# A change to a kernel

A Trainium2 kernel in raw Bass. Each change is traced through the code before it is run; then its result is given, and at the end why.

## The inputs

From the reference program:

~~~python
D_MODEL = 2048
BATCH = 1
SEQ = 256
DEPTH = 2
CHUNK = 64
EPS = 1e-6
N_BRANCH = 3
BRANCH_WIDTH = D_MODEL // 2
S5_WIDTH = BRANCH_WIDTH
S5_GROUP = 16
S5_GROUPS = S5_WIDTH // S5_GROUP
S5_STATE = 64
S5_BLOCK = 128
SSD_INNER = BRANCH_WIDTH
SSD_HEAD_DIM = 64
SSD_HEADS = SSD_INNER // SSD_HEAD_DIM
SSD_GROUPS = 2
SSD_STATE = 128
SSD_CONV = 4
SSD_CONV_DIM = SSD_INNER + 2 * SSD_GROUPS * SSD_STATE
ATT_HEAD_DIM = 64
ATT_HEADS = BRANCH_WIDTH // ATT_HEAD_DIM
ATT_KV_HEADS = 4
ATT_REP = ATT_HEADS // ATT_KV_HEADS
ATT_WIDTH = ATT_HEADS * ATT_HEAD_DIM
ATT_KV_WIDTH = ATT_KV_HEADS * ATT_HEAD_DIM
WINDOW = 128
WINDOW_CHUNKS = WINDOW // CHUNK
ROT_DIM = ATT_HEAD_DIM // 4
ROPE_THETA = 500000.0
IN_SIZES = (S5_WIDTH, S5_WIDTH, SSD_INNER, SSD_CONV_DIM, SSD_HEADS,
            ATT_WIDTH, ATT_KV_WIDTH, ATT_KV_WIDTH, ATT_WIDTH, N_BRANCH * D_MODEL)
D_IN = sum(IN_SIZES)
kernel_name = "hybrid_s5_ssd_swa_gated_trunk"
~~~

The reference program's inputs, by name, type and shape:

~~~text
x: float32 [1, 256, 2048]
norm_w: float32 [2, 2048]
w_in: float32 [2, 2048, 13328]
s5_a_re: float32 [2, 64, 64]
s5_a_im: float32 [2, 64, 64]
s5_b_re: float32 [2, 64, 64, 16]
s5_b_im: float32 [2, 64, 64, 16]
s5_c_re: float32 [2, 64, 16, 64]
s5_c_im: float32 [2, 64, 16, 64]
s5_d: float32 [2, 1024]
s5_log_dt: float32 [2, 64]
s5_w_glu: float32 [2, 1024, 1024]
s5_b_glu: float32 [2, 1024]
ssd_conv_w: float32 [2, 4, 1536]
ssd_conv_b: float32 [2, 1536]
ssd_dt_bias: float32 [2, 16]
ssd_a_log: float32 [2, 16]
ssd_d: float32 [2, 16]
ssd_norm_w: float32 [2, 1024]
att_q_norm: float32 [2, 64]
att_k_norm: float32 [2, 64]
att_sinks: float32 [2, 16]
w_branch: float32 [2, 3, 1024, 2048]
w_out: float32 [2, 2048, 2048]
~~~

## The kernel

This version passes the check below. Parts that the changes do not touch are left out, as marked.

~~~python
import math
from contextlib import ExitStack
import numpy as np
import concourse.bass as bass
from concourse import mybir
F32 = mybir.dt.float32
F32R = mybir.dt.float32r
ALU = mybir.AluOpType
ACT = mybir.ActivationFunctionType
AX = mybir.AxisListType
P = 128
D_MODEL, TOK, DEPTH = 2048, 256, 2
# ... lines 13 to 19 left out
EPS = 1e-6
PAIR = 2048
# ... lines 22 to 28 stand in the diff
U, SG, Z, XS, Q, AG, BC = 0, 8, 16, 24, 32, 40, 48
NSLOT = 52
# ... lines 31 to 38 left out
CC = {}
# ... lines 40 to 52 left out
def constants():
    c = np.zeros((P, NCC), np.float32)
    k = np.arange(P)
    def put(name, a):
        at, w = CC[name]
# ... lines 58 to 91 left out
class Steps:
    def __init__(self, sem, names):
        self.sem, self.names, self.seen = sem, names, []
    def mark(self, ins, name):
        self.seen.append(name)
        ins.then_inc(self.sem, 1)
        return ins
# ... lines 99 to 103 left out
def program(nc, x, norm_w, params, consts, bdense, stream, xs_out, order):
    with ExitStack() as ctx:
        def sem(name):
            return ctx.enter_context(nc.semaphore(name))
        base = (nc.sbuf_base + 31) // 32 * 32
        top = [base]
        def at(name, shape, dt, offset):
            return nc.alloc_sbuf_tensor_at(name, shape, dt, offset=offset)
        def sb(name, shape, dt=F32):
            n = 4
            for d in shape[1:]:
                n *= d
# ... lines 116 to 124 stand in the diff
        proj = sb("proj", [P, NSLOT, TOK])
        ys = at("ys", [P, NSLOT, TOK], F32R, o_proj)
        cst = sb("cst", [P, NCC])
        par = sb("par", [P, NPP])
        nw = sb("nw", [P, DEPTH + 1, KT])
        kt = sb("kt", [P, 2, TOK])
        vt = sb("vt", [P, 2, TOK])
        rstd = sb("rstd", [P, TOK])
# ... lines 133 to 137 left out
        turn_hi = sb("turn_hi", [P, ST], F32R)
# ... lines 139 to 146 stand in the diff
        tA = sb("tA", [P, TOK])
# ... lines 148 to 176 left out
        end = top[0]
        w0 = [work]
        def al(name, shape, dt=F32):
            n = 4
            for d in shape[1:]:
# ... lines 182 to 188 stand in the diff
        wdt_hi = al("wdt_hi", [P, KT, 16], F32R)
# ... lines 190 to 194 left out
        w0[0] = work
        x_old = al("x_old", [P, KT, TOK])
        w0[0] = work
# ... lines 198 to 207 left out
        mm = ctx.enter_context(nc.psum_tensor("mm", [P, 2, 512], F32))
        bs = ctx.enter_context(nc.psum_tensor("bs", [P, 512], F32))
        by = ctx.enter_context(nc.psum_tensor("by", [P, 512], F32))
        b4 = ctx.enter_context(nc.psum_tensor("b4", [P, 512], F32))
        b5 = ctx.enter_context(nc.psum_tensor("b5", [P, 512], F32))
        b6 = ctx.enter_context(nc.psum_tensor("b6", [P, 512], F32))
# ... lines 214 to 219 left out
        landed = [sem(f"landed{i}") for i in range(RAW)]
        hi_done = sem("hi_done")
        lo_done = sem("lo_done")
        pair_done = sem("pair_done")
        in_read = sem("in_read")
# ... lines 225 to 239 left out
        x_new = sem("x_new")
# ... lines 241 to 243 left out
        x_out = sem("x_out")
# ... lines 245 to 248 left out
                s = Steps(sem({"P": "pe", "V": "vec", "A": "act", "G": "pool"}[e] + {"L": "_layer", "M": "_mix", "S": "_s5"}[kind]),
                          None if order is None else order[kind + e])
                steps[kind + e] = s
        LP, LV, LA, LG = (steps["L" + e] for e in "PVAG")
# ... lines 253 to 260 left out
        class Where:
# ... lines 262 to 275 left out
            def wait(self, s, name, back=0):
                self.e.wait_ge(s.sem, self.b[s] + (s.place(name) - back * s.n))
            def settle(self):
                self.e.sem_inc(passed, 1)
        block = ctx.enter_context(nc.Block())
        @block.sync
        def _(e):
            for q in range(4):
                e.dma_start(proj[:, 4 * q:4 * q + 4, :], x[:, 4 * q:4 * q + 4, :]).then_inc(x_in[q], 16)
                if q == 0:
                    e.dma_start(nw[:, 0:DEPTH, :], norm_w).then_inc(nw_in, 16)
            for j in range(RAW):
                e.dma_start(raw[:, j, :], stream[j]).then_inc(landed[j], 16)
            e.dma_start(cst[:], consts).then_inc(const_in, 16)
# ... lines 290 to 315 stand in the diff
                W.settle()
                W.layer(L)
                nb = e.snap(L * N_LAYER + N_BR)
                for n in range(N_GROUP):
                    load(nb, 2 * n)
                    load(nb, 2 * n + 1)
                    for g in (0, 1) if n == 0 else (n + 1,) if n < N_GROUP - 1 else ():
# ... lines 323 to 331 stand in the diff
        @block.gpsimd
        def _(e):
            W = Where(e)
            for s in (LG, MG, SGp):
                e.sem_inc(s.sem, 2 * s.n)
            e.sem_inc(x_out, 64)
            e.sem_inc(x_sum, 1)
            def sum_squares(first, tile, known):
                e.wait_ge(x_sq, first)
                e.wait_ge(x_sum, first)
                W.settle()
                e.tensor_tensor(ssum[:], ssum[:], tile, ALU.add).then_inc(x_sum, 1)
            e.memset(nw[:, DEPTH, :], 1.0).then_inc(nw_pad, 1)
            e.memset(ssum[:], 0.0).then_inc(x_sum, 1)
            for m in range(KT):
                e.wait_ge(x_sq, m + 1)
                e.wait_ge(x_sum, m + 2)
                e.tensor_tensor(ssum[:], ssum[:], proj[:, 16 + m, :], ALU.add).then_inc(x_sum, 1)
            def s5_tile(L, I, more, between):
                W.s5(L, I, more)
                i = I + more
                W.wait(SGp, "end", 1)
# ... lines 354 to 356 left out
                def turns(j):
# ... lines 358 to 362 left out
                    if j == 2 and more:
                        W.wait(MG, "end")
# ... lines 365 to 389 left out
                for g in range(2):
                    rows = slice(64 * g, 64 * g + 64)
                    for r, nm in enumerate(("c_re", "c_im")):
                        W.wait(SGp, "bz1" if (g, r) == (0, 0) else f"cz{g}0" if r else "cz01")
                        SGp.mark(e.tensor_copy(cz[rows, :, r, 16 * g:16 * g + 16],
                                               par[rows, bass.ds(i * 64 + PP[nm][0], 64)].rearrange("p (j h) -> p j h", j=4)),
# ... lines 396 to 398 left out
                W.settle()
                SGp.mark(e.tensor_copy(cur5[:, 12:16], s5p[:, 0, bass.ds(I * 4 + more * 4, 4)]), "decay")
                SGp.mark(e.tensor_copy(cur5[:, 16:17], par[:, bass.ds(i + PP["s5_d"][0], 1)]), "d")
                between()
                turns(2)
                turns(3)
# ... lines 405 to 411 stand in the diff
                W.wait(LV, "prep_end")
                W.wait(LA, "prep_end")
                W.wait(LP, "k_rot")
                W.settle()
                LG.mark(e.memset(cz[:], 0.0), "cz0")
                W.wait(LG, "cz0")
                W.settle()
# ... lines 419 to 423 left out
                with e.Fori(0, 4) as I:
                    def parameters(c):
                        W.tile(L, I, c)
                        i = I * 2 + c
                        W.wait(MV, "end", 2)
                        W.wait(MA, "end", 2)
                        W.wait(MG, "end", 1)
                        W.s5(L, I, 4)
                        W.wait(SGp, "end", 0 if c else 1)
# ... lines 433 to 457 left out
                        MG.mark(e.tensor_copy(cc[:, 29:30], cc[:, 27:28]), "end")
# ... lines 459 to 463 left out
                e.wait_ge(pair_done, e.snap(L * N_LAYER + N_BR + SPLIT))
                e.wait_ge(x_copied, 16)
                e.wait_ge(x_out, e.snap((L + 1) * 64))
# ... lines 467 to 480 left out
        def _(e):
# ... lines 482 to 486 left out
                e.sem_inc(s, 16)
# ... lines 488 to 498 stand in the diff
                return e.snap(L * N_LAYER + I * g + off), e.snap((L * (N_LAYER // RAW) + I * (g // RAW) + (off // RAW + 1)) * 16)
# ... lines 500 to 504 left out
            for m in range(KT):
# ... lines 506 to 513 stand in the diff
                for q in range(4):
                    e.wait_ge(x_w, e.snap(L * 16 + (4 * q + 4)))
                    LA.mark(e.activation(h_hi[:, 4 * q:4 * q + 4, :], proj[:, 32 + 4 * q:36 + 4 * q, :], ACT.Copy), f"xhi{q}")
# ... lines 517 to 523 stand in the diff
                        LA.mark(e.activation(sd[:, 6, 0:16], PR("a_log", 0, 16), ACT.Exp), "exp_a")
                        LA.mark(e.activation(wdt_hi[:], PR("w_dt", 0, KT * 16).rearrange("p (k c) -> p k c", k=KT), ACT.Copy), "wdt_hi")
                        LA.mark(e.activation(bgh[:], PR("b_glu", 0, BT), ACT.Copy, scale=0.5), "bgh")
# ... lines 527 to 535 left out
                    if n == 6:
                        W.wait(LV, "k_raw")
# ... lines 538 to 550 left out
                def sines(j):
                    W.wait(SGp, f"frac{j}")
                    W.wait(SV, f"q2_{j + 2}" if j < 2 else f"q2_{j - 2}", 1 if j < 2 else 0)
                    SA.mark(e.activation(tab[:, j % 2, 1, :], frac[:, j % 2, :], ACT.Sin, scale=TWO_PI), f"sin{j}")
# ... lines 555 to 557 left out
                    SA.mark(e.activation(tab[:, j % 2, 0, :], zabs[:], ACT.Sin, scale=-TWO_PI, bias=C("half_pi")), f"cos{j}")
                def gelu_square():
                    W.wait(SV, "y5")
                    SA.mark(e.activation(t5[:], y5[:], ACT.Square), "y5sq")
# ... lines 562 to 572 stand in the diff
                        if s == 2:
# ... lines 574 to 579 left out
                with e.Fori(0, 4) as I:
                    nb = start(L, N_GATE, I, 12)
# ... lines 582 to 584 left out
                    def gate(g, tok):
                        if tok == 0:
                            e.wait_ge(gate_sum, gb + (g + 1))
                        else:
                            e.wait_ge(pair_done, nb[0] + (QUAD * g + QUAD + SPLIT))
                        e.wait_ge(spilled[tok], sb0 + 16 * g)
                        e.activation(gt[:, tok, :], mm[:, tok, :], ACT.Tanh, scale=rhalf[:, tok:tok + 1]).then_inc(gated, 1)
                    for c in range(2):
# ... lines 593 to 618 left out
                        def pt_out(h):
                            W.wait(MP, f"A2_{h}")
                            W.wait(MP, f"A3_{h}", 1)
                            MA.mark(e.activation(pt[:, h], b5[:, 0:384], ACT.Copy), f"pt{h}")
                        for t in range(6):
# ... lines 624 to 627 left out
                                pt_out(1)
# ... lines 629 to 635 stand in the diff
                            if t == 4:
# ... lines 637 to 670 left out
                W.wait(MV, "end")
                W.wait(MP, "A3_1")
                W.wait(SGp, "end")
                for tok in range(2):
                    e.wait_ge(spilled[tok], e.snap((L + 1) * N_GROUP * 16 + 16))
                nb = start(L, N_SG)
                def sg_tanh(j):
                    if j >= 2:
                        W.wait(LV, f"sg_b{j - 2}")
                    W.wait(LV, "sg_out")
                    LA.mark(e.activation(tsg[:, j % 2], proj[:, SG + 2 * j:SG + 2 * j + 2, :], ACT.Tanh, scale=0.5), f"sg_t{j}")
                def ssd_hi(q):
                    W.wait(LV, f"ssd_w{q}")
                    LA.mark(e.activation(ys[:, XS + 2 * q:XS + 2 * q + 2, :], proj[:, Z + 2 * q:Z + 2 * q + 2, :], ACT.Copy), f"ssd_hi{q}")
                def glu_hi(j):
# ... lines 686 to 692 stand in the diff
                        q = n - 1
                        if q >= 2:
                            W.wait(LP, f"ssd_ss{q - 2}")
                        LA.mark(e.activation(ssq[:, q % 2, :], proj[:, Z + 2 * q:Z + 2 * q + 2, :].rearrange("p a b -> p (a b)"),
# ... lines 697 to 703 left out
                    if n >= 8:
                        j = n - 8
                        e.wait_ge(pair_done, nb[0] + (n + 3))
# ... lines 707 to 721 left out
                def merge_hi(B):
                    for half in range(2):
                        W.wait(LP, f"turn{B}{half}")
                        LA.mark(e.activation(h_hi[:, 4 * B + 2 * half:4 * B + 2 * half + 2, :],
# ... lines 726 to 739 stand in the diff
                    e.dma_start(xs_out[L + 1][:, bass.ds(I * 4, 4), :], proj[:, bass.ds(I * 4, 4), :]).then_inc(x_out, 16)
        @block.vector
        def _(e):
            W = Where(e)
            for s in (LV, MV, SV):
                e.sem_inc(s.sem, 2 * s.n)
# ... lines 746 to 752 stand in the diff
            def flat(a):
                return a.rearrange("p a b -> p (a b)")
# ... lines 755 to 766 left out
            for m in range(KT):
# ... lines 768 to 775 stand in the diff
                for q in range(4):
                    W.wait(LA, f"xhi{q}")
                    LV.mark(tt_(h_lo[:, 4 * q:4 * q + 4, :], proj[:, 32 + 4 * q:36 + 4 * q, :],
                                h_hi[:, 4 * q:4 * q + 4, :].bitcast(F32), ALU.subtract), f"xlo{q}")
# ... lines 780 to 782 left out
                newton(LV, "rs", rstd[:], sv[:, 1, :], sv[:, 0, :])
# ... lines 784 to 879 left out
                for n in range(16):
                    if n == 8:
                        e.wait_ge(x_out, e.snap((L + 1) * 64))
                        W.settle()
                    e.wait_ge(pair_done, nb + (n + 3))
                    bank = mm[:, n % 2, 0:256]
                    if n < 4:
                        LV.mark(tt_(proj[:, BC + n, :], bank, rstd[:], ALU.mult), f"in{n}")
                    elif n < 6:
                        LV.mark(tt_(kt[:, n - 4, :], bank, rstd[:], ALU.mult), "k_raw" if n == 5 else "in4")
                    elif n < 8:
                        for t in range(2):
# ... lines 892 to 903 stand in the diff
                        W.wait(LP, "rtok")
# ... lines 905 to 944 left out
                    if n == 12:
                        LV.mark(tt_(two(kk[:, 0, :]), two(kk[:, 1, :]), twice(C("cos")), ALU.mult), "k_c")
                        W.wait(LP, "k_rot")
# ... lines 948 to 954 stand in the diff
                    p2 = prod2[:]
                    def back(j):
                        p1 = prod[:, j % 2]
# ... lines 958 to 960 left out
                        SV.mark(tt_(p1, bu, tab[:, j % 2, 0, :].unsqueeze(1).broadcast_to([P, 2, TOK]), ALU.mult), f"p1_{j}")
                        W.wait(SV, f"sim{j - 1}" if j else "sim3", 0 if j else 1)
                        SV.mark(tt_(p2, bu, tab[:, j % 2, 1, :].unsqueeze(1).broadcast_to([P, 2, TOK]), ALU.mult), f"p2_{j}")
# ... lines 964 to 999 left out
                with e.Fori(0, 4) as I:
                    nb = e.snap(L * N_LAYER + N_IN + I * 8)
                    W.s5(L, I, 0)
# ... lines 1003 to 1011 stand in the diff
                            back(1)
# ... lines 1013 to 1019 left out
                        if s == 6:
# ... lines 1021 to 1027 stand in the diff
                        if s == 1:
                            forth(0)
# ... lines 1030 to 1042 left out
                        if s == 6:
                            states(3)
# ... lines 1045 to 1051 stand in the diff
                    W.s5(L, I, 4)
                    back, inputs, scan, forth, states, out, gelu_inner, gelu = s5_halves(I, 4)
                    for c in range(2):
# ... lines 1055 to 1057 left out
                        def slot(k):
                            return flat(proj[:, bass.ds(i + k, 1), :])
# ... lines 1060 to 1079 left out
                        for t in range(6):
# ... lines 1081 to 1104 left out
                            if t == 5:
# ... lines 1106 to 1109 left out
                                W.wait(MP, "A3_1")
                                W.wait(MV, "ab")
# ... lines 1112 to 1119 stand in the diff
                            if t == 2:
# ... lines 1121 to 1135 left out
                            if t == 5:
                                MV.mark(e.scalar_tensor_tensor(slot(Z), xc[:], 0.5, tz[:], ALU.mult, ALU.mult), "yz")
                                W.wait(MA, "end")
# ... lines 1139 to 1176 left out
                W.wait(SGp, "end")
                W.wait(MG, "end")
# ... lines 1179 to 1187 left out
                for n in range(12):
                    if n < 8:
                        e.wait_ge(pair_done, nb + (n + 3))
                        LV.mark(tt_(proj[:, SG + n, :], mm[:, n % 2, 0:256], rstd[:], ALU.mult), "sg_out" if n == 7 else f"sg{n}")
                    else:
# ... lines 1193 to 1196 left out
                        pairs = slice(SG + 2 * j, SG + 2 * j + 2)
# ... lines 1198 to 1204 stand in the diff
                    if n == 5:
                        for tok in range(2):
                            e.wait_ge(spilled[tok], e.snap((L + 1) * N_GROUP * 16 + 16))
                            W.settle()
# ... lines 1209 to 1229 left out
                def branch(n, tok):
# ... lines 1231 to 1234 left out
                    else:
                        e.wait_ge(pair_done, nb + (2 * n + 2 + SPLIT))
                    if slot == 0 and B:
                        W.wait(LP, f"turn{B - 1}1")
                    if slot == 2:
                        W.wait(LV, f"br_a{n - 1}{tok}")
                    LV.mark(e.scalar_tensor_tensor((tmp if slot else acc)[:, tok, :], gin[:, n % 2, tok, :], 1.0, mm[:, tok, :],
                                                   ALU.add, ALU.mult), f"br_p{n}{tok}")
                    if slot:
                        W.wait(LV, f"br_p{n}{tok}")
                        LV.mark(tt_(acc[:, tok, :], acc[:, tok, :], tmp[:, tok, :], ALU.add), f"br_a{n}{tok}")
                def merge_lo(B):
                    for half in range(2):
                        W.wait(LA, f"mhi{B}{half}")
                        to = slice(4 * B + 2 * half, 4 * B + 2 * half + 2)
                        LV.mark(e.scalar_tensor_tensor(h_lo[:, to, :], (b4, b5)[half][:].rearrange("p (m t) -> p m t", m=2), 0.5,
# ... lines 1251 to 1261 stand in the diff
                e.wait_ge(nw_pad, 1)
                with e.Fori(0, 4) as I:
                    nb = e.snap(L * N_LAYER + N_OUT + I * 4)
                    e.wait_ge(x_back, e.snap((L + 1) * 16))
                    for j in range(4):
                        e.wait_ge(pair_done, nb + (j + 3))
                        x_tile = flat(proj[:, bass.ds(I * 4 + j, 1), :])
                        tt_(x_tile, mm[:, j % 2, 0:256], flat(x_old[:, bass.ds(I * 4 + j, 1), :]), ALU.add).then_inc(x_new, 1)
                        e.wait_ge(x_new, e.snap(L * 16 + I * 4 + (j + 1)))
# ... lines 1271 to 1277 stand in the diff
            for s in (LP, MP, SP):
                e.sem_inc(s.sem, 2 * s.n)
            e.sem_inc(pair_done, SPLIT)
            def prod3(out, whi, wlo, xhi, xlo, start, stop):
                e.matmul(out, whi, xlo, start=start, stop=False)
                e.matmul(out, wlo, xhi, start=False, stop=False)
                return e.matmul(out, whi, xhi, start=False, stop=stop)
            def pair(nb, j, before=None):
                e.wait_ge(lo_done, nb + (j + 1 + RAW))
                for k in range(KT):
# ... lines 1288 to 1294 stand in the diff
                e.wait_ge(lo_done, nb + (j + 1 + RAW))
                for a in (1, 0) if before else (0, 1):
                    if before and a == 0:
                        before()
# ... lines 1299 to 1305 stand in the diff
                e.wait_ge(lo_done, nb + (j + 1 + RAW))
                for tok in range(2):
                    if first:
                        free(tok)
                    rows = slice(tok * P, tok * P + P)
                    for k in range(QUAD):
                        if before and k % 2 == 0:
# ... lines 1313 to 1321 stand in the diff
            e.wait_ge(const_in, 16)
            with e.Fori(0, DEPTH) as L:
                W.layer(L)
                xs = e.snap(L * 17 + 18)
                def first(q):
                    if q == 0:
                        e.wait_ge(x_sum, xs)
                        LP.mark(e.matmul(b4[:, 0:TOK], C("ones"), ssum[:], start=True, stop=True), "ss")
# ... lines 1330 to 1341 stand in the diff
                        pair(nb, n, first if n == 0 else None)
                    if n == 0:
                        W.wait(LV, "rs_n4")
                        for t in range(2):
                            ins = e.matmul(b5[:, t:t + 1], rstd[:, t * P:t * P + P], C("ident", 1), start=True, stop=True)
                        LP.mark(ins, "rtok")
                    if n == 3:
                        W.wait(LV, "wdt_lo")
                        for k in range(KT):
                            ins = prod3(b6[0:16, 0:256], wdt_hi[:, k, :], wdt_lo[:, k, :], h_hi[:, k, :], h_lo[:, k, :],
                                        k == 0, k == KT - 1)
                        LP.mark(ins, "dt_t")
                    if n == 5:
                        W.wait(LV, "dt_s")
                        W.settle()
                        for t in range(2):
                            ins = e.matmul(b6[:, 256 + t * 16:272 + t * 16], sv[0:16, 0, t * P:t * P + P], C("ident")[0:16, 0:16],
# ... lines 1359 to 1372 left out
                def s5_products(I, more):
                    def bu(j):
                        W.wait(SGp, "bz1")
                        W.wait(SV, f"p2_{j - 1}" if j else "p2_3", 0 if j else 1)
                        for r in range(2):
                            ins = e.matmul(b4[:, r * 256:r * 256 + 256],
# ... lines 1379 to 1381 left out
                    def cs(j):
# ... lines 1383 to 1386 left out
                        for r in range(2):
                            ins = e.matmul(ps_s5[32 * j:32 * j + 32, :], cz[:, j, r, :], prod[:, j % 2, r, :],
                                           start=r == 0, stop=r == 1)
                        SP.mark(ins, f"C{j}")
                    return bu, cs
                W.settle()
                with e.Fori(0, 4) as I:
# ... lines 1394 to 1400 stand in the diff
                        if s == 1:
# ... lines 1402 to 1413 left out
                W.settle()
                with e.Fori(0, 4) as I:
                    nb = e.snap(L * N_LAYER + N_GATE + I * 12)
# ... lines 1417 to 1423 stand in the diff
                        i = I * 2 + c
# ... lines 1425 to 1432 left out
                        def ssd_y(h):
# ... lines 1434 to 1436 left out
                            rows = slice(64 * h, 64 * h + 64)
                            e.matmul(ps_ssd[rows, :], xdt[:, 0, h, :], stt_[:, 0:256], start=True, stop=False)
                            MP.mark(e.matmul(ps_ssd[rows, 128:256], xdt[:, 1, h, :], stt_[:, 256:384], start=False, stop=True), f"ys{h}")
                        def a1(h):
# ... lines 1441 to 1446 left out
                            rows = slice(64 * h, 64 * h + 64)
                            e.matmul(b7[:, 0:128], qh[rows, 0:P], kcur[rows, 0:P], start=True, stop=True)
                            MP.mark(e.matmul(b7[:, 128:384], qh[rows, P:TOK], kcur[rows, :], start=True, stop=True), f"A1_{h}")
                        def a2(h):
                            W.wait(MA, f"pn1{h}")
                            W.wait(MA, f"pt{h ^ 1}", 0 if h else 1)
                            for q in range(3):
                                ins = e.transpose(b5[:, q * P:q * P + P], pr[:, q * P:q * P + P], C("ident"))
                            MP.mark(ins, f"A2_{h}")
                        def a3(h):
                            W.wait(MA, f"pt{h}")
                            W.wait(MV, "yv")
                            rows = slice(64 * h, 64 * h + 64)
# ... lines 1460 to 1476 left out
                        for t in range(6):
# ... lines 1478 to 1485 stand in the diff
                            if t == 1:
                                W.wait(MV, "xc")
                                W.wait(MA, "ex1", 1)
                                for a in range(2):
                                    ins = e.transpose(b6[:, a * P:a * P + P], xc[:, a * P:a * P + P], C("ident"))
                                MP.mark(ins, "xT")
# ... lines 1492 to 1519 left out
                nb = e.snap(L * N_LAYER + N_SG)
                for n in range(12):
# ... lines 1522 to 1531 stand in the diff
                        W.wait(LA, f"ssd_sq{q}")
                        for a in range(2):
                            ins = e.matmul(b4[:, 0:256], C("ones"), ssq[:, q % 2, a * 256:a * 256 + 256],
                                           start=(q == 0 and a == 0), stop=(q == 3 and a == 1))
                        LP.mark(ins, f"ssd_ss{q}")
                sides = [(ys[:, SG:SG + BT, :], ys[:, U:U + BT, :]), (ys[:, XS:XS + BT, :], ys[:, Z:Z + BT, :]),
                         (ys[:, AG:AG + BT, :], ys[:, Q:Q + BT, :])]
                W.wait(MV, "end")
                W.wait(LV, "ssd_lo3")
                W.settle()
                def turn(B):
                    W.wait(LV, f"br_a{3 * B + 2}1")
                    for half in range(2):
                        for m in range(2):
                            for tok in range(2):
                                at_d = (2 * half + m) * P
                                ins = e.transpose((b4, b5)[half][:, m * TOK + tok * P:m * TOK + tok * P + P],
# ... lines 1549 to 1551 left out
                for n in range(N_GROUP):
                    hi_side, lo_side = sides[BRANCHES[n % 3]]
                    def free(tok):
                        if n:
                            W.wait(LV, f"br_p{n - 1}{tok}")
                        else:
                            W.wait(LA, f"glu_t{5 + 2 * tok}")
                    for half in range(2):
                        if n % 3 == 2 and half == 0 and n == 2:
                            W.wait(LV, "glu_lo3")
                        block(nb, 2 * n + half, lambda k: (hi_side[:, QUAD * half + k, :], lo_side[:, QUAD * half + k, :]),
                              half == 0, half == 1, free, branch_sum,
                              (lambda q: turn(n // 3 - 1) if q == 2 else None) if n and n % 3 == 0 and half == 0 else None)
                W.settle()
# ... lines 1566 to 1571 stand in the diff
                        turn(3)
                    W.wait(LV, f"mlo{q}1")
                nb = e.snap(L * N_LAYER + N_OUT)
                for j in range(4):
# ... lines 1576 to 1582 stand in the diff
            twice = 2 if k[0] in "MS" else 1
            n = len(s.seen) // twice
            assert s.seen == s.seen[:n] * twice and len(set(s.seen[:n])) == n, k
            assert order is None or s.names == s.seen[:n]
# ... lines 1587 to 1589 left out
def lay_out(i):
# ... lines 1591 to 1595 left out
    def rows(a):
        return np.broadcast_to(a[:, None, :], (DEPTH, P, a.shape[1]))
    w_in = i["w_in"].reshape(DEPTH, KT, P, -1)
    at = {}
# ... lines 1600 to 1602 left out
        at[n] = o
# ... lines 1604 to 1653 left out
    return {
# ... lines 1655 to 1657 left out
        "stream": np.concatenate([stream, stream[:RAW]]),
    }
def declare(nc, arrays):
    args = [nc.dram_tensor(f"in_{n}", arrays[n].shape, F32, kind="ExternalInput").ap() for n in INPUTS]
    return args + [nc.dram_tensor("out_0", (DEPTH + 1, P, KT, TOK), F32, kind="ExternalOutput").ap()]
def kernel(**inputs):
    import concourse.bacc as _bacc
    from concourse.bass_utils import run_bass_kernel_spmd as _run
# ... lines 1666 to 1672 stand in the diff
    return np.ascontiguousarray(y.transpose(1, 0, 2).reshape(D_MODEL, TOK).T)[None]
~~~

## The check

Each version is built for the chip and then run in the instruction-level simulator with its race detector on. The run must end, and the outputs must be finite and agree with the reference within bounds. A version can fail by a data race, a semaphore race, a deadlock, NaN or inf, wrong values, a read of memory that it has not written, or a refusal by the build. The simulator fills memory that was never written with NaN and refuses most reads of bytes that still belong to an earlier tile.

## Change 1, to the kernel above

~~~diff
--- before.py
+++ after.py
@@ -22,7 +22,7 @@
 WIDE = 512
 QUAD = PAIR // WIDE
 N_GROUP = 12
-RAW, SPLIT = 2, 2
+RAW, LEAD, SPLIT = 4, 3, 2
 N_BC, N_KV, N_U, N_IN, N_GATE = 0, 4, 8, 16, 48
 N_SG, N_GLU, N_BR, N_OUT, N_LAYER = 96, 104, 108, 132, 148
 BRANCHES = (1, 2, 0)
@@ -116,9 +116,10 @@
             o = top[0]
             top[0] += (n + 31) // 32 * 32
             return at(name, shape, dt, o)
+        o_raw = top[0]
         raw = sb("raw", [P, RAW, PAIR])
-        w_hi = sb("w_hi", [P, SPLIT, PAIR], F32R)
-        w_lo = sb("w_lo", [P, SPLIT, PAIR], F32R)
+        w_lo = at("w_lo", [P, RAW, PAIR], F32R, o_raw)
+        w_hi = sb("w_hi", [P, RAW, PAIR], F32R)
         h_hi = sb("h_hi", [P, KT, TOK], F32R)
         h_lo = sb("h_lo", [P, KT, TOK], F32R)
         o_proj = top[0]
@@ -139,8 +140,8 @@
         dta = sb("dta", [P, 2, 2, 16])
         bgh = sb("bgh", [P, BT])
         work = top[0]
-        tab = sb("tab", [P, 2, 2, TOK])
-        prod = sb("prod", [P, 2, 2, TOK])
+        tab = at("tab", [P, 2, 2, TOK], F32, o_proj + SG * TOK * 4)
+        prod = at("prod", [P, 2, 2, TOK], F32, o_proj + (SG + 4) * TOK * 4)
         prod2 = sb("prod2", [P, 2, TOK])
         wst = sb("wst", [P, 2, TOK])
         frac = sb("frac", [P, 2, TOK])
@@ -182,7 +183,7 @@
                 n *= d
             o = w0[0]
             w0[0] += (n + 31) // 32 * 32
-            assert w0[0] <= end
+            assert w0[0] <= nc.sbuf_usable_end
             return at(name, shape, dt, o)
         sp = al("sp", [P, 12, ST])
         cw = al("cw", [P, 2, ST * 16])
@@ -290,26 +291,26 @@
             e.dma_start(xs_out[0], x).then_inc(x_copied, 16)
             W = Where(e)
             def load(nb, j):
-                e.wait_ge(lo_done, nb + (j + 1 + RAW))
+                e.wait_ge(pair_done, nb + (j + 1 + SPLIT))
                 e.dma_start(raw[:, j % RAW, :], stream[nb + (j + RAW)]).then_inc(landed[j % RAW], 16)
             with e.Fori(0, DEPTH) as L:
-                with e.Fori(0, N_GATE // 2 + 1) as I:
-                    nb = e.snap(L * N_LAYER + I * 2)
-                    for j in range(2):
+                with e.Fori(0, N_GATE // RAW) as I:
+                    nb = e.snap(L * N_LAYER + I * RAW)
+                    for j in range(RAW):
                         load(nb, j)
                 with e.Fori(0, 4) as I:
                     nb = e.snap(L * N_LAYER + N_GATE + I * 12)
                     g0 = e.snap(I * 3)
                     gb = e.snap((L * N_GROUP + I * 3) * 2)
                     for s in range(12):
+                        load(nb, s)
                         if s % QUAD == QUAD - 1:
                             for tok in range(2):
                                 e.wait_ge(gated, gb + (s // QUAD * 2 + tok + 3))
                                 e.dma_start(gscr[g0 + s // QUAD][:, tok, :], gt[:, tok, :]).then_inc(spilled[tok], 16)
-                        load(nb, s + 2)
-                with e.Fori(0, (N_BR - N_SG) // 2 - 1) as I:
-                    nb = e.snap(L * N_LAYER + (N_SG + 2) + I * 2)
-                    for j in range(2):
+                with e.Fori(0, (N_BR - N_SG) // RAW) as I:
+                    nb = e.snap(L * N_LAYER + N_SG + I * RAW)
+                    for j in range(RAW):
                         load(nb, j)
                 for tok in range(2):
                     e.wait_ge(spilled[tok], e.snap((L + 1) * N_GROUP * 16 + 16))
@@ -323,9 +324,9 @@
                         if g >= 2:
                             W.wait(LV, f"br_p{g - 2}1")
                         e.dma_start(gin[:, g % 2], gscr[g]).then_inc(gate_in[g % 2], 16)
-                with e.Fori(0, (N_LAYER - N_OUT) // 2) as I:
-                    nb = e.snap(L * N_LAYER + N_OUT + I * 2)
-                    for j in range(2):
+                with e.Fori(0, (N_LAYER - N_OUT) // RAW) as I:
+                    nb = e.snap(L * N_LAYER + N_OUT + I * RAW)
+                    for j in range(RAW):
                         load(nb, j)
             e.wait_ge(x_out, (DEPTH + 1) * 64)
             e.wait_ge(x_copied, 16)
@@ -405,7 +406,7 @@
                 SGp.mark(e.tensor_copy(cur5[:, 18:19], cur5[:, 17:18]), "end")
             with e.Fori(0, DEPTH) as L:
                 W.layer(L)
-                lw = e.snap(L * N_LAYER + RAW + 2)
+                lw = e.snap(L * N_LAYER + RAW + LEAD)
                 e.wait_ge(lo_done, lw)
                 W.settle()
                 e.dma_start(par[:], params[L]).then_inc(par_in, 16)
@@ -488,11 +489,9 @@
             def hi(nb, j):
                 if isinstance(nb, int):
                     e.wait_ge(landed[j % RAW], 16 * (j // RAW + 1))
-                    e.wait_ge(pair_done, nb + (j + 1))
                 else:
                     e.wait_ge(landed[j % RAW], nb[1] + 16 * (j // RAW))
-                    e.wait_ge(pair_done, nb[0] + (j + 1))
-                e.activation(w_hi[:, j % SPLIT, :], raw[:, j % RAW, :], ACT.Copy).then_inc(hi_done, 1)
+                e.activation(w_hi[:, j % RAW, :], raw[:, j % RAW, :], ACT.Copy).then_inc(hi_done, 1)
             def start(L, off, I=None, g=0):
                 if I is None:
                     return e.snap(L * N_LAYER + off), e.snap((L * (N_LAYER // RAW) + (off // RAW + 1)) * 16)
@@ -506,8 +505,8 @@
                 if m % 4 == 0:
                     e.wait_ge(x_in[m // 4], 16)
                 e.activation(proj[:, 16 + m, :], proj[:, m, :], ACT.Square).then_inc(x_sq, 1)
-            hi(0, 0)
-            hi(0, 1)
+            for j in range(LEAD):
+                hi(0, j)
             with e.Fori(0, DEPTH) as L:
                 W.layer(L)
                 e.wait_ge(pair_done, e.snap(L * N_LAYER + SPLIT))
@@ -517,7 +516,7 @@
                 inv_sqrt(LA, "rs", rstd[:], sv[:, 1, :], sv[:, 0, :], lambda: W.wait(LV, "rs_v"))
                 nb = start(L, 0)
                 for n in range(16):
-                    hi(nb, n + 2)
+                    hi(nb, n + LEAD)
                     if n == 0:
                         e.wait_ge(par_in, e.snap((L + 1) * 16))
                         LA.mark(e.activation(sp[:, 0, :], PR("log_dt", 0, ST), ACT.Exp), "s5_dt")
@@ -562,11 +561,13 @@
                 def gelu_tanh():
                     W.wait(SV, "g5b")
                     SA.mark(e.activation(t5[:], t5[:], ACT.Tanh, scale=GELU), "g5t")
+                e.wait_ge(x_out, e.snap((L + 1) * 64))
+                W.settle()
                 with e.Fori(0, 4) as I:
                     nb = start(L, N_IN, I, 8)
                     W.s5(L, I, 0)
                     for s in range(8):
-                        hi(nb, s + 2)
+                        hi(nb, s + LEAD)
                         if s == 0:
                             sines(0)
                             sines(1)
@@ -629,7 +630,7 @@
                             if s % QUAD == QUAD - 1:
                                 gate(s // QUAD, 0)
                                 gate(s // QUAD, 1)
-                            hi(nb, s + 2)
+                            hi(nb, s + LEAD)
                             if t == 0:
                                 W.wait(MP, "q_ss", 1)
                                 MA.mark(e.activation(tq[:], proj[:, bass.ds(i + Q, 1), :], ACT.Square), "q_sq")
@@ -686,7 +687,7 @@
                     W.wait(LV, f"glu_y{j}")
                     LA.mark(e.activation(ys[:, SG + 2 * j:SG + 2 * j + 2, :], proj[:, 2 * j:2 * j + 2, :], ACT.Copy), f"glu_hi{j}")
                 for n in range(12):
-                    hi(nb, n + 2)
+                    hi(nb, n + LEAD)
                     if n == 1:
                         LA.mark(e.activation(g2_hi[:], proj[:, 0:BT, :], ACT.Copy), "g2_hi")
                     if 1 <= n < 5:
@@ -726,14 +727,14 @@
                                              (b4, b5)[half][:].rearrange("p (m t) -> p m t", m=2), ACT.Copy, scale=0.5), f"mhi{B}{half}")
                 nb = start(L, N_BR)
                 for n in range(N_GROUP):
-                    hi(nb, 2 * n + 2)
-                    hi(nb, 2 * n + 3)
+                    hi(nb, 2 * n + LEAD)
+                    hi(nb, 2 * n + 1 + LEAD)
                     if n % 3 == 2:
                         merge_hi(n // 3)
                 with e.Fori(0, 4) as I:
                     nb = start(L, N_OUT, I, 4)
                     for j in range(4):
-                        hi(nb, j + 2)
+                        hi(nb, j + LEAD)
                         e.wait_ge(x_new, e.snap(L * 16 + I * 4 + (j + 1)))
                         W.settle()
                         e.activation(proj[:, bass.ds(I * 4 + (16 + j), 1), :], proj[:, bass.ds(I * 4 + j, 1), :], ACT.Square).then_inc(x_sq, 1)
@@ -746,7 +747,7 @@
             e.sem_inc(lo_done, RAW)
             def lo(nb, j):
                 e.wait_ge(hi_done, nb + (j + 1))
-                e.tensor_tensor(w_lo[:, j % SPLIT, :], raw[:, j % RAW, :], w_hi[:, j % SPLIT, :].bitcast(F32),
+                e.tensor_tensor(w_lo[:, j % RAW, :], raw[:, j % RAW, :], w_hi[:, j % RAW, :].bitcast(F32),
                                 ALU.subtract).then_inc(lo_done, 1)
             def tt_(out, a, b, op):
                 return e.tensor_tensor(out, a, b, op)
@@ -768,8 +769,8 @@
                 if m % 4 == 0:
                     e.wait_ge(x_in[m // 4], 16)
                 e.tensor_scalar(proj[:, 32 + m, :], proj[:, m, :], nw[:, 0, m:m + 1], None, ALU.mult).then_inc(x_w, 1)
-            lo(0, 0)
-            lo(0, 1)
+            for j in range(LEAD):
+                lo(0, j)
             with e.Fori(0, DEPTH) as L:
                 W.layer(L)
                 e.wait_ge(x_w, e.snap((L + 1) * 16))
@@ -892,12 +893,14 @@
                             ins = e.tensor_scalar(vt[:, t, (n - 6) * 128:(n - 5) * 128], mm[:, n % 2, t * 128:t * 128 + 128],
                                                   rtok[:, t:t + 1], None, ALU.mult)
                         LV.mark(ins, f"in{n}")
+                    elif n < 14:
+                        LV.mark(tt_(proj[:, U + n - 8, :], bank, rstd[:], ALU.mult), f"in{n}")
                     else:
-                        LV.mark(tt_(proj[:, U + n - 8, :], bank, rstd[:], ALU.mult), f"in{n}")
+                        tt_(proj[:, U + n - 8, :], bank, rstd[:], ALU.mult).then_inc(in_read, 1)
                     if n == 4:
                         W.wait(LP, "dt_t")
                         LV.mark(tt_(sv[0:16, 0, :], b6[0:16, 0:256], rstd[0:16, :], ALU.mult), "dt_s")
-                    lo(nb, n + 2)
+                    lo(nb, n + LEAD)
                     if n == 0:
                         s5_angles()
                     if n == 1:
@@ -948,7 +951,7 @@
                         chain(tt_(two(kk[:, 3, :]), two(b6[:]), twice(C("sin")), ALU.mult))
                         chain(tt_(ktf, kk[:, 0, :], kk[:, 3, :], ALU.add), "k_fin")
                         chain(e.tensor_scalar(small[:, 9:10], C("half_pi"), 0.0, None, ALU.mult), "prep_end")
-                W.wait(LV, "in15")
+                e.wait_ge(in_read, e.snap(L * 34 + 2))
                 W.settle()
                 def s5_halves(I, more):
                     bu = b4[:].rearrange("p (a b) -> p a b", a=2)
@@ -1003,9 +1006,7 @@
                     back, inputs, scan, forth, states, out, gelu_inner, gelu = s5_halves(I, 0)
                     for s in range(8):
                         e.wait_ge(pair_done, nb + (s + 3))
-                        ins = tt_(flat(proj[:, bass.ds(I * 8 + (16 + s), 1), :]), mm[:, s % 2, 0:256], rstd[:], ALU.mult)
-                        if s == 7:
-                            ins.then_inc(in_read, 1)
+                        tt_(flat(proj[:, bass.ds(I * 8 + (16 + s), 1), :]), mm[:, s % 2, 0:256], rstd[:], ALU.mult).then_inc(in_read, 1)
                         if s == 1:
                             scan(0)
                         if s == 2:
@@ -1021,7 +1022,7 @@
                             forth(3)
                         if s == 7:
                             out()
-                        lo(nb, s + 2)
+                        lo(nb, s + LEAD)
                         if s == 0:
                             back(0)
                             inputs(0)
@@ -1045,7 +1046,7 @@
                         if s == 7:
                             gelu_inner()
                             gelu()
-                e.wait_ge(lo_done, e.snap(L * N_LAYER + N_GATE + 2 + RAW))
+                e.wait_ge(lo_done, e.snap(L * N_LAYER + N_GATE + LEAD + RAW))
                 W.settle()
                 with e.Fori(0, 4) as I:
                     nb = e.snap(L * N_LAYER + N_GATE + I * 12)
@@ -1112,8 +1113,7 @@
                                 MV.mark(e.scalar_tensor_tensor(slot(Q), ps_att, 0.5, ta[:], ALU.mult, ALU.mult), "yatt")
                             if s == 11:
                                 out()
-                            e.wait_ge(pair_done, nb + (s + 3))
-                            lo(nb, s + 2)
+                            lo(nb, s + LEAD)
                             if t == 0:
                                 W.wait(MA, "xc_tanh")
                                 MV.mark(e.scalar_tensor_tensor(xc[:], tt[:], 1.0, xc[:], ALU.add, ALU.mult), "xc")
@@ -1198,7 +1198,7 @@
                         W.wait(LA, f"sg_t{j}")
                         LV.mark(e.scalar_tensor_tensor(proj[:, pairs, :], tsg[:, j % 2], 1.0, proj[:, pairs, :], ALU.add, ALU.mult), f"sg_b{j}")
                         W.wait(LA, f"glu_t{2 * j + 1}")
-                    lo(nb, n + 2)
+                    lo(nb, n + LEAD)
                     if n == 2:
                         W.wait(LA, "g2_hi")
                         LV.mark(tt_(g2_lo[:], proj[:, 0:BT, :], g2_hi[:].bitcast(F32), ALU.subtract), "g2_lo")
@@ -1251,11 +1251,10 @@
                                                        h_hi[:, to, :].bitcast(F32), ALU.mult, ALU.subtract), f"mlo{B}{half}")
                 nb = e.snap(L * N_LAYER + N_BR)
                 for n in range(N_GROUP):
-                    e.wait_ge(pair_done, nb + (2 * n + 1 + SPLIT))
-                    lo(nb, 2 * n + 2)
+                    lo(nb, 2 * n + LEAD)
                     branch(n, 0)
                     branch(n, 1)
-                    lo(nb, 2 * n + 3)
+                    lo(nb, 2 * n + 1 + LEAD)
                     if n % 3 == 2:
                         merge_lo(n // 3)
                 W.settle()
@@ -1271,7 +1270,7 @@
                         W.settle()
                         e.tensor_scalar(flat(proj[:, bass.ds(I * 4 + j + 32, 1), :]), x_tile,
                                         flat(nw[:, bass.ds(L + 1, 1), bass.ds(I * 4 + j, 1)]), None, ALU.mult).then_inc(x_w, 1)
-                        lo(nb, j + 2)
+                        lo(nb, j + LEAD)
         @block.tensor
         def _(e):
             W = Where(e)
@@ -1288,7 +1287,7 @@
                     if before and k % 4 == 0:
                         before(k // 4)
                     w = slice(k * P, k * P + P)
-                    ins = prod3(mm[:, j % 2, 0:256], w_hi[:, j % 2, w], w_lo[:, j % 2, w], h_hi[:, k, :], h_lo[:, k, :],
+                    ins = prod3(mm[:, j % 2, 0:256], w_hi[:, j % RAW, w], w_lo[:, j % RAW, w], h_hi[:, k, :], h_lo[:, k, :],
                                 k == 0, k == KT - 1)
                 ins.then_inc(pair_done, 1)
             def units(nb, j, sides, before=None):
@@ -1299,7 +1298,7 @@
                     xhi, xlo = sides[a]
                     for k in range(BT):
                         w = slice((a * BT + k) * P, (a * BT + k + 1) * P)
-                        ins = prod3(mm[:, j % 2, a * 256:a * 256 + 256], w_hi[:, j % 2, w], w_lo[:, j % 2, w],
+                        ins = prod3(mm[:, j % 2, a * 256:a * 256 + 256], w_hi[:, j % RAW, w], w_lo[:, j % RAW, w],
                                     xhi[:, k, :], xlo[:, k, :], k == 0, k == BT - 1)
                 ins.then_inc(pair_done, 1)
             def block(nb, j, sides, first, last, free, done, before=None):
@@ -1313,9 +1312,9 @@
                             before(2 * tok + k // 2)
                         w = slice(k * WIDE, k * WIDE + WIDE)
                         xhi, xlo = sides(k)
-                        e.matmul(mm[:, tok, :], xhi[:, rows], w_lo[:, j % 2, w], start=first and k == 0, stop=False)
-                        e.matmul(mm[:, tok, :], xhi[:, rows], w_hi[:, j % 2, w], start=False, stop=False)
-                        ins = e.matmul(mm[:, tok, :], xlo[:, rows], w_hi[:, j % 2, w], start=False, stop=last and k == QUAD - 1)
+                        e.matmul(mm[:, tok, :], xhi[:, rows], w_lo[:, j % RAW, w], start=first and k == 0, stop=False)
+                        e.matmul(mm[:, tok, :], xhi[:, rows], w_hi[:, j % RAW, w], start=False, stop=False)
+                        ins = e.matmul(mm[:, tok, :], xlo[:, rows], w_hi[:, j % RAW, w], start=False, stop=last and k == QUAD - 1)
                     if last and tok == 0:
                         ins.then_inc(done, 1)
                 ins.then_inc(pair_done, 1)
@@ -1330,12 +1329,14 @@
                     W.wait(LV, f"xlo{q}")
                 nb = e.snap(L * N_LAYER)
                 for n in range(16):
+                    if n >= 2:
+                        W.wait(LV, ("in0", "in1", "in2", "in3", "in4", "k_raw", "in6", "in7", "in8", "in9", "in10", "in11", "in12", "in13")[n - 2])
                     if n in (6, 7):
                         e.wait_ge(lo_done, nb + (n + 1 + RAW))
                         for t in range(2):
                             for k in range(KT):
                                 w, tok = slice(k * P, k * P + P), slice(t * P, t * P + P)
-                                ins = prod3(mm[:, n % 2, tok], h_hi[:, k, tok], h_lo[:, k, tok], w_hi[:, n % 2, w], w_lo[:, n % 2, w],
+                                ins = prod3(mm[:, n % 2, tok], h_hi[:, k, tok], h_lo[:, k, tok], w_hi[:, n % RAW, w], w_lo[:, n % RAW, w],
                                             k == 0, k == KT - 1)
                         ins.then_inc(pair_done, 1)
                     else:
@@ -1394,7 +1395,9 @@
                     nb = e.snap(L * N_LAYER + N_IN + I * 8)
                     W.s5(L, I, 0)
                     bu, cs = s5_products(I, 0)
+                    rb = e.snap(L * 34 + I * 8)
                     for s in range(8):
+                        e.wait_ge(in_read, rb + (s + 1))
                         pair(nb, s)
                         if s == 0:
                             bu(0)
@@ -1417,7 +1420,7 @@
                     W.s5(L, I, 4)
                     keys = e.snap((L * 4 + I + 1) * 32)
                     freed = e.snap((L * N_GROUP + I * 3) * 2)
-                    in_done = e.snap((L + 1) * 4)
+                    in_done = e.snap(L * 34 + 33)
                     bu, cs = s5_products(I, 4)
                     for c in range(2):
                         W.tile(L, I, c)
@@ -1478,8 +1481,8 @@
                             s = 6 * c + t
                             q = s % QUAD
                             def free(tok):
-                                if s == 0 and tok == 1:
-                                    e.wait_ge(in_read, in_done)
+                                if s == 0:
+                                    e.wait_ge(in_read, in_done + tok)
                                 e.wait_ge(gated, freed + (s // QUAD * 2 + tok + 1))
                             block(nb, s, lambda k: (h_hi[:, QUAD * q + k, :], h_lo[:, QUAD * q + k, :]), q == 0, q == QUAD - 1,
                                   free, gate_sum, halfway(t))
@@ -1522,10 +1525,16 @@
                     if n < 8:
                         if n < 2:
                             e.wait_ge(gated, e.snap((L + 1) * N_GROUP * 2 + (n + 1)))
+                        else:
+                            W.wait(LV, f"sg{n - 2}")
                         pair(nb, n)
                     else:
                         if n == 8:
                             W.wait(LV, "g2_lo")
+                        if n < 10:
+                            W.wait(LV, ("sg6", "sg_out")[n - 8])
+                        else:
+                            W.wait(LA, f"glu_t{2 * n - 19}")
                         units(nb, n, [(g2_hi, g2_lo)] * 2)
                     if 2 <= n < 6:
                         q = n - 2
@@ -1566,6 +1575,8 @@
                 def out_pair(nb, j, before):
                     if j < 2:
                         W.wait(LV, f"br_p{N_GROUP - 1}{j}")
+                    else:
+                        e.wait_ge(x_new, e.snap(L * 16 + (j - 1)))
                     pair(nb, j, before)
                 def ready(q):
                     if q == 2:
@@ -1576,7 +1587,9 @@
                     out_pair(nb, j, ready if j == 0 else None)
                 with e.Fori(0, 3) as I:
                     nb = e.snap(L * N_LAYER + (N_OUT + 4) + I * 4)
+                    read = e.snap(L * 16 + I * 4 + 3)
                     for j in range(4):
+                        e.wait_ge(x_new, read + j)
                         pair(nb, j)
         found = {}
         for k, s in steps.items():
@@ -1666,7 +1679,7 @@
     arrays = lay_out({k: np.asarray(v) for k, v in inputs.items()})
     order = None
     for _ in range(2):
-        nc = _bacc.Bacc("TRN2", target_bir_lowering=False, num_devices=1)
+        nc = _bacc.Bacc("TRN2", target_bir_lowering=False, num_devices=1, dynamic_dma_scratch_size=4096)
         order = program(nc, *declare(nc, arrays), order)
     r = _run(nc, [{f"in_{n}": arrays[n] for n in INPUTS}], core_ids=[0])
     y = r.results[0]["out_0"][DEPTH]
~~~

### Trace

1. Hunks in order.
 - Constants: `RAW` 2 to 4, new `LEAD` = 3, `SPLIT` still 2.
 - Buffers: `w_lo` takes the bytes of `raw`; `w_hi` gets four slots. `tab` and `prod` move to `proj` slots 8–11 and 12–15, and the `al` limit becomes `nc.sbuf_usable_end`.
 - Sync: `load` waits on `pair_done`; loop ranges regrouped.
 - GpSimd: `lw`.
 - ACT: `hi` loses its `pair_done` wait, leads become `LEAD`, a new `x_out` wait stands before the S5 loop.
 - DVE: `lo` works in place, leads become `LEAD`, some `pair_done` waits go, in14 and in15 and every N_IN read increment `in_read`.
 - PE: slots `% RAW`, new waits before each bank of `mm` is rewritten.
 - Builder: `dynamic_dma_scratch_size=4096`.

2. Does the in-place slot have one owner at a time? For stream index 5, slot 1: `load(nb, 1)` waits `pair_done >= nb + 1 + 1 + 2`. The semaphore starts at SPLIT = 2, so 4 means pairs 0 and 1 are complete. The DMA then fills slot 1, `hi` waits `landed[1]`, `lo` waits `hi_done >= 6`, and pair 5 waits `lo_done >= 5+1+4`, with 4 added at the start. `w_hi` slot 1 was last read by pair 1, and the chain load, landed, hi carries that order. The chain DMA → ACT → DVE → PE → DMA is complete. `lo` reads and writes the same elements at the same positions in fp32 `tensor_tensor`; the Trainium skill gives that op no two-port mode, so the partial-overlap hazard of split halves does not arise.

3. Do the landed counts match? 148, 16, 48, 96, 108 and 132 are all multiples of 4, as are the steps 8, 12 and 4. `start` gives (37L + off/4 + 1)*16. `hi(nb, 3)` wants landed[3] at that value; `hi(nb, 4)` adds 16 on landed[0]. Two loads on one semaphore never overlap, because a slot's next load needs its pair done.

4. Are all loads issued once? 12*4 covers 0–47, 4*12 covers 48–95, 3*4 covers 96–107, 24 covers 108–131, 4*4 covers 132–147. The last is stream[295+4] = 299, and the stream has 296 + RAW = 300 rows. `hi` and `lo` stop at 298, so load 299 is never waited for; nothing reads or writes slot 3 afterwards.

5. Old `lo(j)` came after DVE's read of pair j-2, which protected the bank. With LEAD = 3 it follows read j-3, so each phase needs its own wait.
 - Prologue: n = 2..15 index names 0..13: in0–in4, k_raw for 5, in6–in13, each marked by the printed code.
 - N_IN: `in_read` is 34 per layer. I=0 s=0 waits 34L+1 (in14, bank 0), s=1 waits 34L+2 (in15), s=2 waits 34L+3 (read of s=0). I=3 s=7 waits 34L+32, the read of s=5.
 - Gate: `in_done` is 34L+33 for bank 0 (2+31, s=6), and +1 for bank 1. Later groups use `gated`.

6. SG: n = 2..7 wait sg0–sg5, n = 8 and 9 wait sg6 and sg_out, n = 10 and 11 wait glu_t1 and glu_t3. Could DVE also read the GLU bank, at lines left out? In the old code the tok 1 half of block 108 needed only lo(108), issued at n = 10, plus `glu_t7`; so glu_t already had to cover every reader of bank 1 there.

7. Out: j = 2 waits x_new 16L+1, j = 3 waits 16L+2, then `read` = 16L+4I+3, so pair 4 needs read 2. All match. The next layer's pair 0 calls `first(0)`, which waits `x_sum` after every square and so after every `x_new`.

8. Can the branch phase lock? Sync loads gate groups 0 and 1 only after pairs 0 and 1 are done. Indices 0–2 were converted in the SG phase, so both run without `gin`. DVE n=0 does lo(3), whose data came from load 107. Group n=1's pair 2 waits br_p0; load 3 waits pair 3, which needs lo(3), issued before branch(0). `gin` 2 follows pair 3 and br_p0, and DVE's lo(5) before branch(1) needs only load 1. At n=2, hi(8) and lo(8) need pair 4 alone, before the merge; block 6 turns after br_a2. At n=11 index 26 needs pair 22. No cycle.

9. Gate phase: `load(nb, 3)` waits for pair 3, and its spill waits `gated`, written by ACT at s=3 before hi(6). hi(s+3) needs pair s-1, where old hi(s+2) needed pair s, so the new waits are weaker and close no cycle.

10. Does a weaker wait unprotect a read? ACT's `q_sq` at gate I=0 reads slot 32, written by DVE in I=2, s=0. hi(51) waits for load 47, hence pair 47, whose `in_read` wait of 34L+32 covers that write. Slot 40, written at I=3 s=0, is covered too. `g2_hi` at SG n=1 now needs only pair 96 instead of 97. Old pair 97 implied DVE's lo(97) at s=11; ACT's `W.wait(MV, "end")` stands before. The place of the MV end mark is left out, though the printed t=5 code puts its wait on MA end after that lo.

11. `tab` is 2*2*256*4 = 4096 bytes, four slots; `prod` the same. They replace x slots 8–15. ACT writes `tab` after its new wait, `x_out >= (L+1)*64`: 64 is preset in layer 0, and layer 1 needs the four 16-increment stores. ACT also waited every `x_w`, so DVE's reads are over. DVE waits `x_out` at n = 8 before `prod`. N_IN writes slots 16–47 and U is 0–7, so nothing collides. The SG writes at pair 96 follow the last C product on PE's queue and DVE's own reads. First reads follow p1 and the sines, so no stale x is consumed.

12. Space: raw, w_hi and w_lo were 48 KiB and are 64; tab and prod free 8. Shrinking the default scratch, 16 KiB by the Trainium skill's SBUF page, to 4096 bytes frees 12. Growth of 8 fits within it as far as `top` shows; the `al` total is left out. The `al` groups now lie 8 KiB later relative to the later `sb` buffers. Prologue users end at prep_end, which GpSimd waits for, and ACT waits all spills before SG, with `g2_lo` ordered behind `g2_hi`. The full list of buffers is left out.

13. `lw` = 148L+7: preset 4 plus three leads. In layer 1 it is 155, reached after lo(150) at the end of the out loop, as 4+151. The gate entry wait 48+3+4 matches lo(50). Names in14 and in15 vanish; the only printed wait on in15 was replaced.

14. No fault is found on the printed lines. The riskiest new access is the DMA into bytes PE reads as `w_lo`; `e.wait_ge(pair_done, nb + (j + 1 + SPLIT))` closes it. Remaining doubt lies in the unseen overlays and the scratch size. The forecast is a pass.

Verdict before the run: it passes the check (chance of passing: 77 in 100).

### Result

The version failed with a semaphore race.

~~~text
SemaphoreRace: The program ends on core 0 but no engine of the core is ordered after these semaphore increments. Wait for each on core 0 before the program ends (a plain Pool drain also waits for Pool's own DMAs):
  semaphore $103 landed3: SP (I-706) (incremented it to 1200)
~~~

## Trying a fix

The message says that SP's increment of `landed3` to 1200 has no engine ordered after it at the end. The preset loads give each `landed` semaphore 16. The two layers issue 296 loads, 74 per slot, so slot 3 ends at 75 * 16 = 1200 with stream row 299. ACT starts with `LEAD` = 3 conversions, so its last call, `hi(nb, j + LEAD)` at index 292 + 6 = 298, waits on `landed[2]`. Rows 296 to 298 are covered; row 299 is not. Raising `RAW` to 4 while `LEAD` is 3 set this off. Step 4 saw the unawaited load but called it harmless. A repair needs one wait for 1200. The end of the sync block already collects `x_out` and `x_copied`, and a wait there leaves the load loops uniform.

~~~diff
--- before.py
+++ after.py
@@ -329,4 +329,5 @@
                     for j in range(RAW):
                         load(nb, j)
+            e.wait_ge(landed[RAW - 1], (DEPTH * N_LAYER // RAW + 1) * 16)
             e.wait_ge(x_out, (DEPTH + 1) * 64)
             e.wait_ge(x_copied, 16)
~~~

The new count is (2 * 148 // 4 + 1) * 16 = 1200, the value in the message, so SP is ordered after the last transfer. That load needs only pair 295, which does not depend on the new wait, so no deadlock arises. No buffer or other count changes. The remaining risk is wrong values that the race report hid, or another unordered increment at the end; the message names only this one, so a pass is likely. Chance of passing: 90 in 100.

The patched version passed the check.

The passing run confirms that the wait for `landed[RAW - 1]` orders the last increment before the program ends, and the check found no second fault behind it; the patched version was not run on a chip. The patch cures the fault and gives up no line of change 1. Load 299 still fetches a row that is not converted, and SP's end now waits for it.

## Why change 1 failed

The rule comes from the message: before the program ends, some engine of the core must be ordered after every DMA's semaphore increment, even that of a DMA whose data stays unused.

Before the change the lead was 2 and equal to `RAW`: 298 loads, last `hi` index 297, every load waited for. The closing waits on `x_out` and `x_copied` were therefore enough. Nothing reads slot 3 after the last load, so the output is not at risk from it.

The trace in hindsight. Step 4 reached the deciding fact and passed over it. It was assumed that a load without a reader is harmless; the DMA also carries `.then_inc(landed[j % RAW], 16)`, and the end of the program was never tested against it.

The printed code showed what was needed. The sync block ends with waits on `x_out` and `x_copied`, which shows that outstanding DMAs are collected there, and in the failing version no wait on `landed` stands beside them. Comparing the prologues would have exposed the mismatch: `for j in range(RAW)` loads four, `for j in range(LEAD)` converts three, where both numbers used to be 2.

Step 14 then stated that no fault was found and left load 299 out of its doubts. The counts of step 3 hold, and the patched version builds its wait on the same arithmetic.

To carry over. When a change alters how far loads or their consumers run ahead, count loads against consumers to the last trip, and check that some engine is ordered after every surplus DMA's semaphore increment before the program ends. A wait on any engine of the core does this, and for Pool's own DMAs the message also allows a plain Pool drain.
